# A change to a kernel

A Trainium2 kernel in Tile. Each change is traced through the code before it is run; then its result is given, and at the end why.

## The inputs

From the reference program:

~~~python
D_MODEL = 1024
BATCH = 1
SEQ = 512
DEPTH = 2
HEAD_DIM = 64
A_Q_HEADS = 8
A_KV_HEADS = 2
A_GROUP = A_Q_HEADS // A_KV_HEADS
WINDOW = 128
BLOCK = 128
ROPE_THETA = 500000.0
ROPE_DIM = HEAD_DIM // 4
A_WIDTH = A_Q_HEADS * HEAD_DIM
KV_WIDTH = A_KV_HEADS * HEAD_DIM
B_GROUPS = 8
B_GROUP_DIM = 64
B_WIDTH = B_GROUPS * B_GROUP_DIM
CHUNK = 128
EVEN_IN_WIDTH = A_WIDTH + 2 * KV_WIDTH + 2 * B_WIDTH
EVEN_MIX_WIDTH = A_WIDTH + B_WIDTH
POOL_WINDOWS = (2, 4, 8, 16)
POOL_GROUPS = len(POOL_WINDOWS)
POOL_WIDTH = D_MODEL
POOL_GROUP_DIM = POOL_WIDTH // POOL_GROUPS
MEM_LEN = 256
X_HEADS = 4
X_HEAD_DIM = D_MODEL // X_HEADS
N_EXPERTS = 16
N_EXPERT_GROUPS = 4
EXPERTS_PER_GROUP = N_EXPERTS // N_EXPERT_GROUPS
TOP_K = 2
D_EXPERT = D_MODEL // 2
ALPHA = (2.0 * DEPTH) ** 0.25
BETA = (8.0 * DEPTH) ** -0.25
LN_EPS = 1e-5
kernel_name = "hybrid_swa_sgu_pool_memxattn_groupmoe"
~~~

The reference program's inputs, by name, type and shape:

~~~text
x: float32 [1, 512, 1024]
mem: float32 [1, 256, 1024]
positions: int32 [1, 512]
router_w: float32 [1024, 16]
router_bias: float32 [16]
l0_w_in: float32 [1024, 1792]
l0_sinks: float32 [8]
l0_sgu_ln_g: float32 [512]
l0_sgu_ln_b: float32 [512]
l0_sgu_w: float32 [8, 128, 128]
l0_sgu_b: float32 [8, 128]
l0_w_out: float32 [1024, 1024]
l0_ln1_g: float32 [1024]
l0_ln1_b: float32 [1024]
l0_xq: float32 [1024, 1024]
l0_xkv: float32 [1024, 2048]
l0_xo: float32 [1024, 1024]
l0_ln2_g: float32 [1024]
l0_ln2_b: float32 [1024]
l0_e_gate: float32 [16, 1024, 512]
l0_e_up: float32 [16, 1024, 512]
l0_e_down: float32 [16, 512, 1024]
l0_ln3_g: float32 [1024]
l0_ln3_b: float32 [1024]
l1_w_in: float32 [1024, 1024]
l1_pool_w: float32 [4, 256, 256]
l1_pool_scale: float32 [1024]
l1_w_out: float32 [1024, 1024]
l1_ln1_g: float32 [1024]
l1_ln1_b: float32 [1024]
l1_xq: float32 [1024, 1024]
l1_xkv: float32 [1024, 2048]
l1_xo: float32 [1024, 1024]
l1_ln2_g: float32 [1024]
l1_ln2_b: float32 [1024]
l1_e_gate: float32 [16, 1024, 512]
l1_e_up: float32 [16, 1024, 512]
l1_e_down: float32 [16, 512, 1024]
l1_ln3_g: float32 [1024]
l1_ln3_b: float32 [1024]
~~~

## The kernel

This version passes the check below. Parts that the changes do not touch are left out, as marked.

~~~python
import math
from contextlib import ExitStack
import concourse.bass as bass
import concourse.tile as tile
from concourse import mybir
from concourse._compat import with_exitstack
from concourse.bass import ds
from concourse.masks import make_identity
F32 = mybir.dt.float32
F32R = mybir.dt.float32r
BF = mybir.dt.bfloat16
I32 = mybir.dt.int32
AF = mybir.ActivationFunctionType
ALU = mybir.AluOpType
AX = mybir.AxisListType
ENG = mybir.EngineType
PSUM = bass.MemoryType.PSUM
DRAM = bass.MemoryType.DRAM
D = 1024
KC = D // 128
SEQ = 512
NT = SEQ // 128
MEM = 256
NE = 16
DE = 512
ALPHA = 4.0 ** 0.25
EPS = 1e-5
NEG = -1.0e30
LOW = -3.0e38
SKIP = 8192
UNITS = 44
MM_BANKS = 4
DEPTH = 4
MOE_DEPTH = {"l0_": 25, "l1_": 29}
SHARED = [None, None, False, False]
STAT1 = "VVVA"
BIAS1 = "PPPV"
TURN_AT = 9
V_BEFORE = 1
POOLED = (2,)
PLOOK = 1
NORM_FROM = 4
IN_FLIGHT = 4
GATE_DEPTH = {"l0_": 26, "l1_": 33}
LAST_AHEAD = 1
POOL_W_SPLITS = 2
XO_DEPTH = {"l0_": 18, "l1_": 22}
END_DEPTH = 8
LOOK = 3
MOE_LOOK = 3
SPLIT_AT = 3
ORDER = mybir.DependencyInfo(mybir.DependencyClass.Sync, mybir.DependencyReason.DATA)
INV_FREQ = [1.0, 0.1939227432012558, 0.03760603070259094, 0.007292664609849453,
            0.0014142135623842478, 0.00027424818236552154, 5.3182957344688475e-05,
            1.0313385246263351e-05]
def two_pi_parts():
    parts, rest = [], 2.0 * math.pi
    for _ in range(3):
        m, e = math.frexp(rest)
        p = math.ldexp(math.floor(m * 256.0), e - 8)
        parts.append(p)
        rest -= p
    return parts + [rest]
def dram_rows(ap, n):
    return bass.AP(tensor=ap.tensor, offset=ap.offset, ap=[[0, 128], [1, n]])
@with_exitstack
def kernel_body(ctx: ExitStack, tc: tile.TileContext, I, out, stop=None):
    nc = tc.nc
    pool = lambda name, bufs, **kw: ctx.enter_context(tc.tile_pool(name=name, bufs=bufs, **kw))
    consts = pool("consts", 1)
    units = pool("units", UNITS)
# ... lines 72 to 76 left out
    vec = nc.vector
    mm = nc.tensor.matmul
    transpose = nc.tensor.transpose
    def unit(shape, dt=F32, name="u"):
        return units.tile(shape, dt, name=name, tag="u")
    def mmt(name="mm"):
        return mmp.tile([128, 512], F32, name=name, tag="mm")
    def tpt(name="tp"):
        return tpp.tile([128, 4, 128], F32, name=name, tag="tp")
    def sm(shape, dt=F32, name="sm", bufs=None):
        bufs = bufs or (1 if name[:2] in ("r_", "r4", "r1", "o_") else 2)
        return small.tile(shape, dt, name=name, tag=name, bufs=bufs)
    def tok(t):
        return slice(t * 128, (t + 1) * 128)
    class Stream:
        def __init__(self):
            self.specs, self.span = [], {}
            self.on_pool = set()
            self.raw, self.ready = {}, {}
            self.loaded = self.split = 0
            self.depth, self.look = DEPTH, LOOK
            self.after, self.loads = None, []
            self.limit = self.last_ahead = 1 << 30
        def plan(self, key, w):
            k, n = w.shape
            a = 1024 // n
            first = len(self.specs)
            for i in range(0, k // 128, a):
                self.specs.append((w[i * 128:(i + a) * 128].rearrange("(j p) n -> p j n", p=128), a, n))
            self.span[key] = (first, len(self.specs))
        def pump(self, upto):
            while self.loaded < min(upto, self.limit, len(self.specs)):
                ap, a, n = self.specs[self.loaded]
                raw = unit([128, a, n], name="raw")
                self.last = nc.sync.dma_start(raw, ap)
                self.loads.append(self.last)
                for other in [self.after] + self.loads[-1 - IN_FLIGHT:-IN_FLIGHT]:
                    if other is not None:
                        tc.add_manual_dep(self.last.ins, other.ins.name, ORDER, reason="urgent transfers go first")
                self.after = None
                self.raw[self.loaded] = raw
                self.loaded += 1
        def prepare(self, upto):
            while self.split < min(upto, len(self.specs)):
                i = self.split
                self.pump(i + 1 + self.depth)
                raw = self.raw.pop(i)
                _, a, n = self.specs[i]
                hi = unit([128, a, n], F32R, name="whi")
                first = act(hi, raw, AF.Copy)
                lo = unit([128, a, n], F32R, name="wlo")
                eng = nc.gpsimd if i in self.on_pool else vec
                self.last_split = [first, eng.tensor_sub(lo, raw, hi.bitcast(F32))]
                self.ready[i] = (a, hi, lo)
                self.split += 1
        def take(self, key):
            return Taken(self, *self.span[key])
    class Taken:
        def __init__(self, stream, first, end):
            self.stream, self.first, self.end = stream, first, end
        def __getitem__(self, k):
            st = self.stream
            i = self.first + k // st.specs[self.first][1]
            st.prepare(max(i + 1, min(i + 1 + st.look, st.last_ahead)))
            a, hi, lo = st.ready[i]
            return hi[:, k % a], lo[:, k % a]
    W = Stream()
    halves = lambda key, w, c0=0: [W.plan((key, n), w[:, c0 + n * 512:c0 + (n + 1) * 512]) for n in range(2)]
    def plan():
        w_in = I["l0_w_in"]
        W.plan("q", w_in[:, 0:512])
        W.plan("kv", w_in[:, 512:768])
        W.plan("bv", w_in[:, 1280:1792])
        W.plan("bu", w_in[:, 768:1280])
        halves("l0_k", I["l0_xkv"])
        for p in ("l0_", "l1_"):
            if p == "l1_":
                halves("l1_v", I["l1_xkv"], D)
                W.plan(("w_in", 1), I["l1_w_in"][:, 512:])
                W.plan(("w_in", 0), I["l1_w_in"][:, :512])
                W.plan("pool_w", I["l1_pool_w"].rearrange("g c d -> (g c) d"))
            halves(p + "w_out", I[p + "w_out"])
            halves(p + "xq", I[p + "xq"])
            if p == "l0_":
                halves("l0_v", I["l0_xkv"], D)
            halves(p + "xo", I[p + "xo"])
            if p == "l0_":
                halves("l1_k", I["l1_xkv"])
            wg, wu, wd = I[p + "e_gate"], I[p + "e_up"], I[p + "e_down"]
            W.plan((p, "g", 0), wg[0])
            W.plan((p, "u", 0), wu[0])
            for e in range(NE):
                if e + 1 < NE:
                    W.plan((p, "g", e + 1), wg[e + 1])
                W.plan((p, "d", e), wd[e])
                if e + 1 < NE:
                    W.plan((p, "u", e + 1), wu[e + 1])
    plan()
    first, end = W.span["pool_w"]
    W.on_pool.update(range(first, first + POOL_W_SPLITS))
    ident = consts.tile([128, 128], F32, name="ident")
    make_identity(nc, ident)
    X = []
    for t in range(NT):
        x = consts.tile([128, D], F32, name=f"x{t}")
        nc.sync.dma_start(x, I["x"][0, tok(t)])
        X.append(x)
        W.pump(t + 1)
    half_neg = consts.tile([128, 16], F32, name="half_neg")
    vec.memset(half_neg, -0.5)
    class Split:
        def __init__(self, n=SEQ, name="xT"):
            self.per = 1024 // n
            self.h = [unit([128, self.per, n], F32R, name + "h") for _ in range(KC // self.per)]
            self.l = [unit([128, self.per, n], F32R, name + "l") for _ in range(KC // self.per)]
        def hi(self, k, s=slice(None)):
            return self.h[k // self.per][:, k % self.per, s]
        def lo(self, k, s=slice(None)):
            return self.l[k // self.per][:, k % self.per, s]
    class SplitHalves:
        def __init__(self, name):
            self.h, self.l = ([[unit([128, 4, 256], F32R, name + i) for _ in range(2)] for _ in range(2)] for i in "hl")
        def at(self, part, k, s):
            half, a = s.start // 256, s.start % 256
            return part[half][k // 4][:, k % 4, a:a + s.stop - s.start]
        def hi(self, k, s):
            return self.at(self.h, k, s)
        def lo(self, k, s):
            return self.at(self.l, k, s)
    def split_to(hi, lo, src):
        act(hi, src, AF.Copy)
        vec.tensor_sub(lo, src, hi.bitcast(F32))
    def transpose_split(rows, dst, t, chunks=range(KC)):
        s = tok(t)
        step = min(dst.per, 4)
        for c0 in chunks[::4]:
            tp = tpt()
            for j in range(4):
                transpose(tp[:, j], rows(c0 + j), ident)
            for j in range(0, 4, step):
                i, o = (c0 + j) // dst.per, (c0 + j) % dst.per
                split_to(dst.h[i][:, o:o + step, s], dst.l[i][:, o:o + step, s], tp[:, j:j + step])
    def x_rows(t):
        return lambda c: X[t][:, c * 128:(c + 1) * 128]
    def turn_x(xT, t):
        transpose_split(x_rows(t), xT, t)
        yield
    def mm3(ps, sh, sl, mh, ml, first, last):
        mm(ps, sh, mh, start=first, stop=False)
        mm(ps, sh, ml, start=False, stop=False)
        return mm(ps, sl, mh, start=False, stop=last)
    def rows_together(xT, w, n, evac):
        acc = [mmt() for _ in range(NT)]
        for k in range(KC):
            h, l = w[k]
            for t in range(NT):
                mm3(acc[t][:, :n], xT.hi(k, tok(t)), xT.lo(k, tok(t)), h, l, k == 0, k == KC - 1)
        for t in range(NT):
            evac(t, acc[t][:, :n])
    def rows_of_tile(xT, w, n, t):
        ps = mmt()[:, :n]
        for k in range(KC):
            h, l = w[k]
            mm3(ps, xT.hi(k, tok(t)), xT.lo(k, tok(t)), h, l, k == 0, k == KC - 1)
        return ps
    def cols(xT, w, evac):
        acc = [mmt() for _ in range(4)]
# ... lines 244 to 254 left out
    def all_cols(xT, w, evac, chunks=range(4)):
        acc = {m: mmt() for m in chunks}
        for k in range(KC):
            h, l = w[k]
            for m in chunks:
                s = tok(m)
                mm3(acc[m], h[:, s], l[:, s], xT.hi(k), xT.lo(k), k == 0, k == KC - 1)
        for m in chunks:
            evac(m, acc[m])
    class Norm:
        def __init__(self, g, b):
            self.g = unit([128, D], name="ln_g")
            nc.gpsimd.dma_start(self.g, dram_rows(g, D))
            self.b = unit([128, D], name="ln_b")
            nc.gpsimd.dma_start(self.b, dram_rows(b, D))
            self.st = {}
        def residual(self, t, n, ps):
            xs = X[t][:, n * 512:(n + 1) * 512]
            vec.scalar_tensor_tensor(xs, xs, ALPHA, ps, op0=ALU.mult, op1=ALU.add)
            self.stats_of(t, n, xs)
        def rs_of(self, var, scale=1.0):
            rs = sm([128, 2], name="ln_rs", bufs=4)
            vec.tensor_scalar(rs[:, 0:1], var, scale, EPS, op0=ALU.mult, op1=ALU.add)
            nc.gpsimd.tensor_tensor(rs[:, 1:2], rs[:, 0:1], half_neg[:, 0:1], op=ALU.pow)
            return rs[:, 1:2]
        def stats_of(self, t, n, src):
            if t not in self.st:
                self.st[t] = sm([128, 2, 6], name="ln_st", bufs=5)
            vec.bn_stats(self.st[t][:, n], src)
        def norm(self, t, src=None, on_pool=False):
            mv = sm([128, 2], name="ln_mv", bufs=4)
            vec.bn_aggr(mv, self.st[t])
            self.apply(t, src or [X[t]], mv[:, 0:1], ALU.subtract, self.rs_of(mv[:, 1:2]), on_pool)
        def shared_norm(self, t, src=None, on_pool=False):
            src = src or [X[t]]
            mv = sm([128, 6], name="ln_sums", bufs=4)
            junk = unit([128, D], name="junk")
            c = D // len(src)
            for n, a in enumerate(src):
                act(junk[:, :c], a, AF.Copy, accum_out=mv[:, n:n + 1])
            if len(src) == 2:
                vec.tensor_tensor(mv[:, 0:1], mv[:, 0:1], mv[:, 1:2], op=ALU.add)
            vec.tensor_scalar_mul(mv[:, 2:3], mv[:, 0:1], -1.0 / D)
            for n, a in enumerate(src):
                act(junk[:, :c], a, AF.Square, bias=mv[:, 2:3], accum_out=mv[:, 3 + n:4 + n])
            if len(src) == 2:
                vec.tensor_tensor(mv[:, 3:4], mv[:, 3:4], mv[:, 4:5], op=ALU.add)
            self.apply(t, src, mv[:, 2:3], ALU.add, self.rs_of(mv[:, 3:4], 1.0 / D), on_pool)
        def apply(self, t, src, mean, op, rs, on_pool):
            x, c = X[t], D // len(src)
            for n, a in enumerate(src):
                s = slice(n * c, (n + 1) * c)
                vec.scalar_tensor_tensor(x[:, s], a, mean, self.g[:, s], op0=op, op1=ALU.mult)
            if on_pool:
                act(x, x, AF.Copy, scale=rs)
                nc.gpsimd.tensor_tensor(x, x, self.b, op=ALU.add)
            else:
                vec.scalar_tensor_tensor(x, x, rs, self.b, op0=ALU.mult, op1=ALU.add)
    def project_and_norm(xT, key, ln, then, fill=iter(())):
        rows_together(xT, W.take((key, 0)), 512, lambda t, ps: ln.residual(t, 0, ps))
        w = W.take((key, 1))
        live = []
        def advance():
            for g in list(live):
                if next(g, live) is live:
                    live.remove(g)
        for t in range(NT):
            ln.residual(t, 1, rows_of_tile(xT, w, 512, t))
            ln.norm(t)
            advance()
            live.append(then(t))
        while live:
            next(fill, None)
            advance()
    def mem_split():
        mT = Split(MEM, "memT")
        for t in range(2):
            rows = unit([128, D], name="mem")
            nc.gpsimd.dma_start(rows, I["mem"][0, tok(t)])
            transpose_split(lambda c: rows[:, c * 128:(c + 1) * 128], mT, t)
        return mT
    def mem_keys(key, mT, kT):
        for n in range(2):
            w = W.take((key, n))
            for m in range(4):
                ps = mmt()[:, :MEM]
                s = tok(m)
                for k in range(KC):
                    h, l = w[k]
                    mm3(ps, h[:, s], l[:, s], mT.hi(k), mT.lo(k), k == 0, k == KC - 1)
                act(kT[n][:, m], ps, AF.Copy)
                yield
    def mem_values(key, mT, v):
        for n in range(2):
            w = W.take((key, n))
            for t in range(2):
                act(v[t][:, n * 512:(n + 1) * 512], rows_of_tile(mT, w, 512, t), AF.Copy)
                yield
    def steps(gen, n):
        for _ in range(n):
            next(gen, None)
    def rope_tables():
        pos_i = sm([128, NT], I32, name="pos_i", bufs=1)
        nc.gpsimd.dma_start(pos_i, I["positions"][0].rearrange("(t p) -> p t", p=128))
        pos = sm([128, NT], name="pos", bufs=1)
        vec.tensor_copy(pos, pos_i)
        inv = sm([128, 8], name="inv", bufs=1)
        for j, f in enumerate(INV_FREQ):
            nc.gpsimd.memset(inv[:, j:j + 1], f)
        ang = sm([128, NT, 8], name="ang", bufs=1)
        vec.tensor_tensor(ang, pos[:, :, None].to_broadcast([128, NT, 8]),
                          inv[:, None, :].to_broadcast([128, NT, 8]), op=ALU.mult)
        magic = 12582912.0
        cs = []
        for name, quarter in (("cos", 0.25), ("sin", 0.0)):
            n = sm([128, NT, 8], name="turns")
            vec.tensor_scalar(n, ang, 1.0 / (2.0 * math.pi), quarter, op0=ALU.mult, op1=ALU.add)
            vec.tensor_scalar_add(n, n, magic)
            vec.tensor_scalar_add(n, n, -magic)
            r = sm([128, NT, 8], name="angle")
            src = ang
            for p in two_pi_parts():
                vec.scalar_tensor_tensor(r, n, -p, src, op0=ALU.mult, op1=ALU.add)
                src = r
            if quarter:
                vec.tensor_scalar_add(r, r, math.pi / 2.0)
            vec.tensor_scalar(r, r, 3.1415925, -3.1415925, op0=ALU.min, op1=ALU.max)
            o = consts.tile([128, NT, 2, 8], F32, name=name)
# ... lines 383 to 386 left out
    def even_mixer(xT):
        qr = [unit([128, 2, 512], name="q") for _ in range(2)]
        kv = unit([128, NT, 256], name="kv")
        w = W.take("q")
        W.look = 0
        acc = [mmt() for _ in range(NT)]
        def products(t, i):
            for k in range(2 * i, 2 * i + 2):
                mm3(acc[t], xT.hi(k, tok(t)), xT.lo(k, tok(t)), *w[k], k == 0, k == KC - 1)
        with tc.manual_schedule(engines={ENG.PE, ENG.Activation, ENG.DVE}):
            transpose_split(x_rows(0), xT, 0)
# ... lines 398 to 407 left out
        W.look = LOOK
        for t in range(NT):
            act(qr[t // 2][:, t % 2], acc[t], AF.Copy)
        setup = ExitStack()
        for i in W.last_split:
            setup.enter_context(tc.issue_after(i.ins))
        cos, sin = rope_tables()
        sk8 = consts.tile([128, 8], F32, name="sinks8")
        nc.gpsimd.dma_start(sk8, dram_rows(I["l0_sinks"], 8))
        sk = consts.tile([128, 2, 4], F32, name="sinks")
# ... lines 418 to 422 left out
        mask = consts.tile([128, 256], F32, name="band")
# ... lines 424 to 455 left out
        def scores(b, g):
# ... lines 457 to 459 left out
            S = unit([128, 4, 256], name="S")
# ... lines 461 to 481 left out
        def values(b, g, S, den):
            blocks = [b - 1, b] if b else [b]
            nb = len(blocks)
            PT = unit([128, 4, 2, 128], name="PT")
# ... lines 486 to 505 left out
        def dense():
            for key, dst in (("bv", bv), ("bu", bu)):
                w = W.take(key)
                for t in range(NT):
                    act(dst[t // 2][:, t % 2], rows_of_tile(xT, w, 512, t), AF.Gelu_apprx_tanh)
                    yield
# ... lines 512 to 514 left out
        bs = consts.tile([128, 8], F32, name="sgu_b")
        nc.gpsimd.dma_start(bs, I["l0_sgu_b"].rearrange("g t -> t g"))
        per_group = lambda a: a[:, :, None].to_broadcast([128, 8, 64])
        def gate_norm(t):
# ... lines 519 to 531 left out
            vec.tensor_tensor(v2, v2, gbt[:, 0], op=ALU.mult)
            vec.tensor_tensor(v2, v2, gbt[:, 1], op=ALU.add)
        def gate_mix(t):
            v2, u2 = bv[t // 2][:, t % 2], bu[t // 2][:, t % 2]
            v3 = v2.rearrange("p (g c) -> p g c", g=8)
            ps = mmt()
            for g in range(8):
                mm(ps[:, g * 64:(g + 1) * 64], wsT[:, g], v3[:, g], start=True, stop=True)
            vec.tensor_tensor(v3, ps.rearrange("p (g c) -> p g c", g=8), per_group(bs), op=ALU.add)
            vec.tensor_tensor(u2, u2, v2, op=ALU.mult)
        fill = dense()
        pend = None
        rotate(0)
        for b in range(NT):
            if b + 1 < NT:
                rotate(b + 1)
            for g in range(2):
                s = scores(b, g)
                steps(fill, 1)
                if pend:
                    values(*pend)
# ... lines 553 to 558 left out
        nc.gpsimd.dma_start(ws, I["l0_sgu_w"].rearrange("g t s -> t g s"))
        nc.gpsimd.affine_select(ws, ws, pattern=[[0, 8], [-1, 128]], base=0, channel_multiplier=1,
                                compare_op=ALU.is_ge, fill=0.0)
        wsT = unit([128, 8, 128], name="sgu_wT")
        for q in range(2):
            tp = tpt()
            for j in range(4):
                transpose(tp[:, j], ws[:, 4 * q + j], ident)
            act(wsT[:, 4 * q:4 * q + 4], tp, AF.Copy)
        memT = mem_split()
        mem_kT = [unit([128, 4, MEM], name="mkT") for _ in range(2)]
        fill = mem_keys("l0_k", memT, mem_kT)
        values(*pend)
        mT = Split(name="mixT")
        for t in range(NT):
            gate_mix(t)
            transpose_split(lambda c: mixA[t // 2][:, t % 2, c * 128:(c + 1) * 128], mT, t, range(4))
            steps(fill, 1)
            transpose_split(lambda c: bu[t // 2][:, t % 2, (c - 4) * 128:(c - 3) * 128], mT, t, range(4, 8))
        steps(fill, 9)
        return mT, memT, mem_kT
    def odd_mixer(xT, done):
        inv = consts.tile([128, 16], F32, name="inv_count")
        for j in range(16):
            nc.gpsimd.memset(inv[:, j:j + 1], 1.0 / (j + 1))
        psc = consts.tile([128, KC], F32, name="pool_scale")
        nc.gpsimd.dma_start(psc, I["l1_pool_scale"].rearrange("(c p) -> p c", p=128))
        pT = Split(name="poolT")
        def pooled(g, h):
            win = 2 << g
            src, sh = h, 1
            eng = nc.gpsimd if g in POOLED else vec
            bufs = [unit([128, 2, SEQ], name="sums") for _ in range(min(g + 1, 2))]
            while sh < win:
                d = bufs[0] if src is not bufs[0] else bufs[1]
                eng.tensor_copy(d[:, :, :sh], src[:, :, :sh])
                eng.tensor_tensor(d[:, :, sh:], src[:, :, sh:], src[:, :, :SEQ - sh], op=ALU.add)
                src, sh = d, 2 * sh
            edge = src[:, :, :win - 1]
            vec.tensor_tensor(edge, edge, inv[:, None, :win - 1].to_broadcast([128, 2, win - 1]), op=ALU.mult)
            vec.tensor_tensor(edge, edge, h[:, :, :win - 1], op=ALU.subtract)
            rest = src[:, :, win - 1:]
            vec.scalar_tensor_tensor(rest, rest, 1.0 / win, h[:, :, win - 1:], op0=ALU.mult, op1=ALU.subtract)
            split_to(pT.h[g], pT.l[g], src)
        hT = {g: unit([128, 2, SEQ], name="hT") for g in (2, 3, 0, 1)}
        evac = lambda n: lambda m, ps: act(hT[2 * n + m // 2][:, m % 2], ps, AF.Copy)
        yield from cols(xT, W.take(("w_in", 1)), evac(1))
        W.prepare(W.span[("w_in", 0)][1])
        pooled(3, hT[3])
        pooled(2, hT[2])
        w = W.take(("w_in", 0))
        for g in (1, 0):
            all_cols(xT, w, evac(0), (2 * g, 2 * g + 1))
            pooled(g, hT[g])
        W.look = PLOOK
        w = W.take("pool_w")
        mT = Split(name="mapT")
        for g in (3, 2, 1, 0):
            for m in range(2):
                ps = mmt()
                for k in range(2):
                    h, l = w[2 * g + k]
                    mm3(ps, h[:, tok(m)], l[:, tok(m)], pT.hi(2 * g + k), pT.lo(2 * g + k), k == 0, k == 1)
                c = 2 * g + m
                act(mT.hi(c), ps, AF.Copy, scale=psc[:, c:c + 1])
                vec.scalar_tensor_tensor(mT.lo(c), ps, psc[:, c:c + 1], mT.hi(c).bitcast(F32),
                                         op0=ALU.mult, op1=ALU.subtract)
        W.look = LOOK
        done.append(mT)
    def pair(name):
        return [unit([128, 2, SEQ], F32R, name=name + i) for i in "hl"]
    def halves_of(x, shape, name):
        hi, lo = (unit(shape, F32R, name=name + i) for i in "hl")
        split_to(hi, lo, x)
        return hi, lo
    def queries(xT, key, kT, qT):
        for n in range(2):
            def evac(m, ps):
                hi, lo = qT[2 * n + m // 2]
                split_to(hi[:, m % 2], lo[:, m % 2], ps)
            if n:
                kT[:] = [halves_of(k, [128, 4, MEM], "xk") for k in kT]
                all_cols(xT, W.take((key, n)), evac)
            else:
                qT += [pair("xqT") for _ in range(4)]
                yield from cols(xT, W.take((key, n)), evac)
    def cross_attention(qT, kT, v, fill):
        PT = [pair("xPT") for _ in range(4)]
        def scores(t):
            S = unit([128, 4, MEM], name="xS")
            m = sm([128, 4], name="x_m")
            nm = sm([128, 4], name="x_nm")
            den = sm([128, 2, 4], name="x_den")
            s = tok(t)
            for hp in range(2):
                ps = mmt().rearrange("p (h k) -> p h k", h=2)
                for i in range(2):
                    h = 2 * hp + i
                    for j in range(2):
                        c = 2 * h + j
                        (qh, ql), (kh, kl) = qT[h], kT[c // 4]
                        mm3(ps[:, i], qh[:, j, s], ql[:, j, s], kh[:, c % 4], kl[:, c % 4], j == 0, j == 1)
                hs = slice(2 * hp, 2 * hp + 2)
                vec.tensor_reduce(m[:, hs], ps, axis=AX.X, op=ALU.max)
# ... lines 663 to 671 left out
        def turn(t, S):
            for hp in range(2):
                tp = tpt()
                for i in range(2):
                    for k in range(2):
                        transpose(tp[:, 2 * i + k], S[:, 2 * hp + i, k * 128:(k + 1) * 128], ident)
                for i in range(2):
                    hi, lo = PT[2 * hp + i]
                    split_to(hi[:, :, tok(t)], lo[:, :, tok(t)], tp[:, 2 * i:2 * i + 2])
        oT = SplitHalves("oT")
        def mix(half):
            ts = slice(half * 256, half * 256 + 256)
            for c in range(KC):
                h, j = c // 2, c % 2
                s = slice(c * 128, (c + 1) * 128)
                ps = mmt()[:, :256]
                for k in range(2):
                    mm3(ps, vs[k][0][:, s], vs[k][1][:, s], PT[h][0][:, k, ts], PT[h][1][:, k, ts], k == 0, k == 1)
                split_to(oT.hi(c, ts), oT.lo(c, ts), ps)
# ... lines 691 to 705 left out
    class Tables:
        def __init__(self):
            self.w = consts.tile([128, KC, NE], F32, name="router_w")
            nc.gpsimd.dma_start(self.w, I["router_w"].rearrange("(k p) e -> p k e", p=128))
            self.b = consts.tile([128, NE], F32, name="router_b")
            nc.gpsimd.dma_start(self.b, dram_rows(I["router_bias"], NE))
            small_ints = dict(allow_small_or_imprecise_dtypes=True)
            self.slot = consts.tile([128, 128], F32, name="slot")
            nc.gpsimd.iota(self.slot, pattern=[[1, 128]], base=1, channel_multiplier=0, **small_ints)
            self.desc = consts.tile([128, NE], F32, name="desc")
            nc.gpsimd.iota(self.desc, pattern=[[-1, NE]], base=NE, channel_multiplier=0, **small_ints)
            self.ones = consts.tile([128, 128], BF, name="ones_b")
            nc.gpsimd.memset(self.ones, 1.0)
            self.upto = consts.tile([128, 128], BF, name="upto")
            nc.gpsimd.affine_select(self.upto, self.ones, pattern=[[1, 128]], base=0, channel_multiplier=-1,
                                    compare_op=ALU.is_ge, fill=0.0)
            self.tok = consts.tile([128, NT, NE, 5], BF, name="tokv")
            f = consts.tile([128, 2, NT], F32, name="tokf")
# ... lines 724 to 727 left out
    class Router:
        def __init__(self, p, tb):
            self.p, self.tb = p, tb
            self.x_dram = dram.tile([SEQ, D], F32, name=p + "x")
            self.y_dram = dram.tile([SEQ, D], F32, name=p + "y")
            self.lg = sm([128, NT, NE], name="r_lg")
            self.idx = sm([128, NE], I32, name="r_idx")
            self.ws = sm([128, NE], name="r_ws")
            self.mk = sm([128, NT, NE], BF, name="r_mk")
            self.pos = sm([128, NT, NE], name="r_pos")
# ... lines 738 to 810 left out
        def weights(self):
            tt = vec.tensor_tensor
            wt, den = self.ex, sm([128, NT], name="r4_den")
            tt(wt, wt, self.mk, op=ALU.mult)
            vec.tensor_reduce(den, wt, axis=AX.X, op=ALU.add)
            vec.reciprocal(den, den)
            tt(wt, wt, den[:, :, None].to_broadcast([128, NT, NE]), op=ALU.mult)
            for i in range(3):
                part = self.tb.tok[:, :, :, 2 + i]
                vec.tensor_copy(part, wt)
                if i < 2:
                    tt(wt, wt, part, op=ALU.subtract)
        def largest(self):
            tot = tpt("tot")[:, 0, :NE]
            for t in range(NT):
                mm(tot, self.tb.ones, self.mk[:, t], start=t == 0, stop=t == NT - 1)
            most = sm([128, 1], name="r_most")
            vec.tensor_reduce(most, tot, axis=AX.X, op=ALU.max)
            self.most = sm([128, 1], I32, name="r_mosti")
            vec.tensor_copy(self.most, most)
        def one_hot(self, pos):
            oh = sm([128, NT, 128], BF, name="r_oh", bufs=2)
            vec.tensor_tensor(oh, self.tb.slot[:, None, :].to_broadcast([128, NT, 128]),
                              pos.to_broadcast([128, NT, 128]), op=ALU.is_equal)
            return oh
        def slots_to_tokens(self, e):
            oh = unit([128, NT, 128], name="oh")
            vec.tensor_tensor(oh, self.tb.slot[:, None, :].to_broadcast([128, NT, 128]),
                              self.pos[:, :, e:e + 1].to_broadcast([128, NT, 128]), op=ALU.is_equal)
            tp = tpt()
            for t in range(NT):
                transpose(tp[:, t], oh[:, t], ident)
            back = unit([128, NT, 128], F32R, name="back")
            act(back, tp, AF.Copy)
            return back
        def sums(self, ps, oh, table, a, b):
            for t in range(NT):
                mm(ps[:, a:b], oh[:, t], table[:, t, a:b], start=t == 0, stop=t == NT - 1)
        def set_rows(self, idx, ps):
            row = sm([128, NE], name="r_row")[:, :idx.shape[1]]
            vec.tensor_reduce(row, ps[:, :, 0:2], axis=AX.X, op=ALU.add)
            vec.tensor_scalar_add(idx, row, float(SKIP))
        def set_weights(self, ws, ps):
            vec.tensor_reduce(ws, ps[:, :, 2:5], axis=AX.X, op=ALU.add)
        def index(self, es, between=None):
            n = len(es)
            s = slice(es[0], es[0] + n)
            ps = tpt("idx").rearrange("p a b -> p (a b)")[:, :8 * n].rearrange("p (e c) -> p e c", c=8)
            ohs = []
            for i, e in enumerate(es):
                ohs.append(self.one_hot(self.pos[:, :, e:e + 1]))
                self.sums(ps[:, i], ohs[-1], self.tb.tok[:, :, e], 0, 2 if between else 5)
            self.set_rows(self.idx[:, s], ps)
            if between:
                between()
                for i, e in enumerate(es):
                    self.sums(ps[:, i], ohs[i], self.tb.tok[:, :, e], 2, 5)
            self.set_weights(self.ws[:, s], ps)
        def fetch(self, xg, idx):
            return nc.gpsimd.indirect_dma_start(
                out=xg, out_offset=None, in_=self.x_dram[:],
                in_offset=bass.IndirectOffsetOnAxis(ap=idx, axis=0), bounds_check=SEQ - 1, oob_is_err=False)
        def store(self, ye, idx):
            return nc.gpsimd.indirect_dma_start(
                out=self.y_dram[:], out_offset=bass.IndirectOffsetOnAxis(ap=idx, axis=0),
                in_=ye, in_offset=None, bounds_check=SEQ - 1, oob_is_err=False, compute_op=ALU.add)
    def expert_rows(w, xT, between=None):
        ps = mmt()
        for k in range(KC):
            mm3(ps, xT.hi(k), xT.lo(k), *w[k], k == 0, k == KC - 1)
            if k == SPLIT_AT and between:
                between()
        return ps
    def moe(r, before_gate, keep):
        p, tb = r.p, r.tb
        groups = {0: [0], 1: [1], 2: [2], 3: [3, 4], 5: [5, 6, 7], 8: list(range(8, 16))}
        def fetch(e):
            if e < NE:
                return r.fetch(X[e % NT], r.idx[:, e:e + 1])
        def turned(e):
            xT = Split(128, "xgT")
            transpose_split(lambda c: X[e % NT][:, c * 128:(c + 1) * 128], xT, 0)
            return xT
        def second():
            W.after = fetch(1)
            r.weights()
            r.largest()
        def begin():
            fetch(0)
            r.index(groups[1], second)
        W.pump(W.split + GATE_DEPTH[p])
        r.index(groups[0], begin)
        xT = turned(0)
        before_gate()
        if p == "l0_":
            W.limit = W.span[("l1_v", 1)][1]
        g_ps = expert_rows(W.take((p, "g", 0)), xT)
        r.index(groups[2])
        fetch(2)
        u_ps = expert_rows(W.take((p, "u", 0)), xT)
        nxt = turned(1)
        for e in range(NE):
            W.depth = max(MOE_DEPTH[p] - e, END_DEPTH)
            if e == NE - 1 and not keep:
                ln = Norm(I[p + "ln3_g"], I[p + "ln3_b"])
            if e == TURN_AT and keep:
                r.back = r.slots_to_tokens(NE - 1)
            h = unit([128, DE], name="h")
            act(h, g_ps, AF.Silu)
            mul = vec.tensor_tensor(h, h, u_ps, op=ALU.mult)
            hT = unit([128, 2, 4, 128], F32R, name="hT")
            def turn_h():
                tp = tpt()
                for j in range(4):
                    transpose(tp[:, j], h[:, j * 128:(j + 1) * 128], ident)
                split_to(hT[:, 0], hT[:, 1], tp)
            if e + 1 < NE:
                g_ps = expert_rows(W.take((p, "g", e + 1)), nxt, turn_h)
            else:
                W.last_ahead = 1 << 30
                turn_h()
            w = W.take((p, "d", e))
            acc = [mmt() for _ in range(2)]
            half = lambda n: slice(n * 512, (n + 1) * 512)
            scale = r.ws[:, e:e + 1]
            def product(n, k):
                return mm3(acc[n], hT[:, 0, k], hT[:, 1, k], w[k][0][:, half(n)], w[k][1][:, half(n)], k == 0, k == 3)
            if e + 1 < NE or not keep:
                ye = unit([128, D], name="ye")
# ... lines 940 to 942 left out
                for n in range(2):
                    if n and e == NE - 1:
                        vec.tensor_scalar_mul(ye[:, half(n)], acc[n], scale)
                    else:
                        ev = act(ye[:, half(n)], acc[n], AF.Copy, scale=scale)
                st = r.store(ye, r.idx[:, e:e + 1])
                r.last = [mul, end, ev, st]
                if e == NE - 1:
                    W.after = st
                if e == NE - 2 and keep:
                    ln = Norm(I[p + "ln3_g"], I[p + "ln3_b"])
                    for t in range(NT):
                        nc.gpsimd.dma_start(X[t], r.y_dram[tok(t)])
            else:
                r.yh, r.yl = (unit([128, 2, 512], F32R, name="ye" + i) for i in "hl")
                for n in range(2):
                    for k in range(4):
                        end = product(n, k)
                    ev = act(r.yh[:, n], acc[n], AF.Copy, scale=scale)
                    lo = vec.scalar_tensor_tensor(r.yl[:, n], acc[n], scale, r.yh[:, n].bitcast(F32),
                                                  op0=ALU.mult, op1=ALU.subtract)
                r.last = [mul, end, ev, lo, st]
            if e + 1 < NE:
                if e + 3 in groups:
# ... lines 967 to 970 left out
                def turn_x():
                    nonlocal nxt
                    nxt = turned(e + 2)
# ... lines 974 to 976 left out
        return ln
    def overflow(r, keep):
        p, tb = r.p, r.tb
        wg, wu, wd = I[p + "e_gate"], I[p + "e_up"], I[p + "e_down"]
        with ExitStack() as after:
            for i in [W.last] + r.last:
                after.enter_context(tc.issue_after(i.ins))
            most = nc.values_load(r.most[0:1, 0:1], min_val=0, max_val=SEQ,
                                  skip_runtime_bounds_check_because="a count of tokens")
        with tc.If(most > 128):
            with tc.For_i(1, NT, 1):
                vec.tensor_scalar_add(r.pos, r.pos, -128.0)
                with tc.For_i(0, NE, 1) as e:
                    oh = r.one_hot(r.pos[:, :, ds(e, 1)])
                    tv = sm([128, NT, 5], BF, name="o_tv")
                    vec.tensor_copy(tv, tb.tok[:, :, ds(e, 1)].rearrange("p t e c -> p t (e c)"))
                    ps = tpt("idx")[:, 0, :5]
                    r.sums(ps, oh, tv, 0, 5)
                    idx = sm([128, 1], I32, name="o_idx")
# ... lines 996 to 999 left out
                    r.fetch(xg, idx)
                    xT = unit([128, KC, 128], name="rxT")
                    for q in range(2):
                        tp = tpt()
                        for j in range(4):
                            transpose(tp[:, j], xg[:, (4 * q + j) * 128:(4 * q + j + 1) * 128], ident)
                        act(xT[:, 4 * q:4 * q + 4], tp, AF.Copy)
                    acc = []
                    for w in (wg, wu):
                        ps = mmt()
                        for i in range(4):
                            raw = unit([128, 2, 512], name="raw")
                            nc.sync.dma_start(raw, w[ds(e, 1), i * 256:(i + 1) * 256].rearrange(
                                "e (j p) n -> p (e j) n", p=128))
                            for j in range(2):
                                k = 2 * i + j
                                mm(ps, xT[:, k], raw[:, j], start=k == 0, stop=k == KC - 1)
                        acc.append(ps)
                    h = unit([128, DE], name="h")
                    act(h, acc[0], AF.Silu)
                    vec.tensor_tensor(h, h, acc[1], op=ALU.mult)
                    hT = unit([128, 4, 128], name="hT")
                    tp = tpt()
                    for j in range(4):
                        transpose(tp[:, j], h[:, j * 128:(j + 1) * 128], ident)
                    act(hT, tp, AF.Copy)
                    ye = unit([128, D], name="ye")
                    acc = [mmt() for _ in range(2)]
                    for k in range(4):
                        raw = unit([128, D], name="raw")
                        nc.sync.dma_start(raw, wd[ds(e, 1), k * 128:(k + 1) * 128].rearrange("e p n -> p (e n)"))
                        for n in range(2):
                            mm(acc[n], hT[:, k], raw[:, n * 512:(n + 1) * 512], start=k == 0, stop=k == 3)
                    for n in range(2):
                        act(ye[:, n * 512:(n + 1) * 512], acc[n], AF.Copy, scale=ws)
                    r.store(ye, idx)
            if keep:
                for t in range(NT):
                    nc.sync.dma_start(X[t], r.y_dram[tok(t)])
    def combine(r, ln, then):
        for t in range(NT):
            W.after = nc.scalar.dma_start(X[t], r.y_dram[tok(t)])
        W.limit = len(W.specs)
        for t in range(NT):
            if SHARED[t] is None:
                for n in range(2):
                    ln.stats_of(t, n, X[t][:, n * 512:(n + 1) * 512])
                ln.norm(t)
            else:
                ln.shared_norm(t)
            then(t)
    def combine_last(r, ln):
        for t in range(NT):
            ps = [tpt().rearrange("p a b -> p (a b)") for _ in range(2)] if t < 2 else [mmt() for _ in range(2)]
            for n in range(2):
                mm(ps[n], ident, X[t][:, n * 512:(n + 1) * 512], start=True, stop=False)
                mm(ps[n], r.back[:, t], r.yh[:, n], start=False, stop=False)
                mm(ps[n], r.back[:, t], r.yl[:, n], start=False, stop=True)
            if STAT1[t] == "V":
                for n in range(2):
                    ln.stats_of(t, n, ps[n])
                ln.norm(t, ps, BIAS1[t] == "P")
            else:
                ln.shared_norm(t, ps, BIAS1[t] == "P")
            nc.sync.dma_start(out[0, tok(t)], X[t])
    def finish():
        for t in range(NT):
            nc.sync.dma_start(out[0, tok(t)], X[t])
    def norm(p, i):
        return Norm(I[f"{p}ln{i}_g"], I[f"{p}ln{i}_b"])
    xT = Split()
    tb = None
    for layer in range(2):
        p = f"l{layer}_"
        if layer == 0:
            mT, memT, kT = even_mixer(xT)
            v = [unit([128, D], name="v") for _ in range(2)]
            vfill = mem_values("l0_v", memT, v)
        else:
            steps(mix, 9)
            mT = mixed[0]
        ln = norm(p, 1)
        x1T = Split(name="x1T")
        qT = []
        ask = queries(x1T, p + "xq", kT, qT)
        project_and_norm(mT, p + "w_out", ln, lambda t: turn_x(x1T, t), ask)
        steps(ask, 9)
        if stop == p + "ln1":
            return finish()
        oT = cross_attention(qT, kT, v, vfill)
        ln = norm(p, 2)
        if layer == 0:
            tb = Tables()
        r = Router(p, tb)
        W.depth = XO_DEPTH[p]
        kfill = iter(())
        if layer == 0:
            kT = [unit([128, 4, MEM], name="mkT") for _ in range(2)]
            kfill = mem_keys("l1_k", memT, kT)
        project_and_norm(oT, p + "xo", ln, r.tile_in, kfill)
        if stop == p + "ln2":
            return finish()
        W.depth, W.look = MOE_DEPTH[p], MOE_LOOK
        if layer == 0:
            ln = moe(r, lambda: steps(kfill, 9), False)
            v = [unit([128, D], name="v") for _ in range(2)]
            vfill = mem_values("l1_v", memT, v)
        else:
            ln = moe(r, lambda: None, True)
        W.depth, W.look = DEPTH, LOOK
        if layer == 0:
            steps(vfill, V_BEFORE)
            overflow(r, False)
            xT = Split()
            mixed = []
            mix = odd_mixer(xT, mixed)
            def then(t):
                transpose_split(x_rows(t), xT, t)
                if t == 1:
                    steps(vfill, 9)
                    steps(mix, 1)
            combine(r, ln, then)
            if stop == p + "ln3":
                return finish()
        else:
            overflow(r, True)
            combine_last(r, ln)
_INS = ["x", "mem", "positions", "router_w", "router_bias",
        "l0_w_in", "l0_sinks", "l0_sgu_ln_g", "l0_sgu_ln_b", "l0_sgu_w", "l0_sgu_b", "l0_w_out",
        "l0_ln1_g", "l0_ln1_b", "l0_xq", "l0_xkv", "l0_xo", "l0_ln2_g", "l0_ln2_b",
        "l0_e_gate", "l0_e_up", "l0_e_down", "l0_ln3_g", "l0_ln3_b",
        "l1_w_in", "l1_pool_w", "l1_pool_scale", "l1_w_out",
        "l1_ln1_g", "l1_ln1_b", "l1_xq", "l1_xkv", "l1_xo", "l1_ln2_g", "l1_ln2_b",
        "l1_e_gate", "l1_e_up", "l1_e_down", "l1_ln3_g", "l1_ln3_b"]
_OUTS = [((1, 512, 1024), 'float32')]
def kernel(**inputs):
    import numpy as _np
    import concourse.bacc as _bacc
    import concourse.tile as _tile
    from concourse import mybir as _mybir
    from concourse.bass_utils import run_bass_kernel_spmd as _run
    nc = _bacc.Bacc("TRN2", target_bir_lowering=False, num_devices=1)
    arrays, args = {}, {}
    for name in _INS:
        a = _np.ascontiguousarray(inputs[name])
        arrays[f"in_{name}_dram"] = a
        args[name] = nc.dram_tensor(f"in_{name}_dram", a.shape, _mybir.dt.from_np(a.dtype), kind="ExternalInput").ap()
    outs = []
    for i, (shape, dtype) in enumerate(_OUTS):
        dt = _mybir.dt.from_np(_np.dtype(dtype))
        outs.append(nc.dram_tensor(f"out_{i}_dram", shape, dt, kind="ExternalOutput").ap())
    with _tile.TileContext(nc) as tc:
        kernel_body(tc, args, outs[0])
    r = _run(nc, [arrays], core_ids=[0])
    got = tuple(r.results[0][f"out_{i}_dram"] for i in range(len(_OUTS)))
    return got[0]
~~~

## The check

Each version is built for the chip and then run in the instruction-level simulator with its race detector on. The run must end, and the outputs must be finite and agree with the reference within bounds. A version can fail by a data race, a semaphore race, a deadlock, NaN or inf, wrong values, a read of memory that it has not written, or a refusal by the build. The simulator fills memory that was never written with NaN and refuses most reads of bytes that still belong to an earlier tile. Tile gives a tile its slot at its first write; tiles of one tag take their slots in the order in which the code first writes them, while other ready work may be reordered; a deadlock over slots is found when the kernel is built. The race detector takes semaphore waits and drains, with what follows from them, as order. Queue order serves between TensorE's matmuls and transposes, except in the row-tile case below; on another engine it does not order a compute instruction's write after an earlier compute instruction's read, whatever the distance. It also counts as data races, when nothing orders them, two engines on one PSUM bank and 32-partition quadrant, reads included; two matmuls from different row tiles of one tiling mode into one bank and quadrant; and two Pool instructions in which different Q7 cores both read or both write the same 16 partitions, the cores being counted from each operand's start partition. A wait on an engine's compute instruction covers its earlier compute instructions. Most reads of SBUF or PSUM bytes last written under another tensor's name are refused, padding included.

## Change 1, to the kernel above

~~~diff
--- before.py
+++ after.py
@@ -151,9 +151,10 @@
         halves("l0_k", I["l0_xkv"])
         for p in ("l0_", "l1_"):
             if p == "l1_":
-                halves("l1_v", I["l1_xkv"], D)
+                W.plan(("l1_v", 0), I["l1_xkv"][:, D:D + 512])
                 W.plan(("w_in", 1), I["l1_w_in"][:, 512:])
                 W.plan(("w_in", 0), I["l1_w_in"][:, :512])
+                W.plan(("l1_v", 1), I["l1_xkv"][:, D + 512:])
                 W.plan("pool_w", I["l1_pool_w"].rearrange("g c d -> (g c) d"))
             halves(p + "w_out", I[p + "w_out"])
             halves(p + "xq", I[p + "xq"])
@@ -350,6 +351,19 @@
             for t in range(2):
                 act(v[t][:, n * 512:(n + 1) * 512], rows_of_tile(mT, w, 512, t), AF.Copy)
                 yield
+    def mem_values_late(key, mT, v):
+        w = W.take((key, 0))
+        for t in range(2):
+            act(v[t][:, :512], rows_of_tile(mT, w, 512, t), AF.Copy)
+            yield
+        w = W.take((key, 1))
+        acc = [mmt() for _ in range(2)]
+        for k in range(KC):
+            for t in range(2):
+                mm3(acc[t], mT.hi(k, tok(t)), mT.lo(k, tok(t)), *w[k], k == 0, k == KC - 1)
+        for t in range(2):
+            act(v[t][:, 512:], acc[t], AF.Copy)
+        yield
     def steps(gen, n):
         for _ in range(n):
             next(gen, None)
@@ -577,7 +591,7 @@
             transpose_split(lambda c: bu[t // 2][:, t % 2, (c - 4) * 128:(c - 3) * 128], mT, t, range(4, 8))
         steps(fill, 9)
         return mT, memT, mem_kT
-    def odd_mixer(xT, done):
+    def odd_mixer(xT, done, fill):
         inv = consts.tile([128, 16], F32, name="inv_count")
         for j in range(16):
             nc.gpsimd.memset(inv[:, j:j + 1], 1.0 / (j + 1))
@@ -610,6 +624,7 @@
         for g in (1, 0):
             all_cols(xT, w, evac(0), (2 * g, 2 * g + 1))
             pooled(g, hT[g])
+        steps(fill, 9)
         W.look = PLOOK
         w = W.take("pool_w")
         mT = Split(name="mapT")
@@ -902,8 +917,6 @@
         r.index(groups[0], begin)
         xT = turned(0)
         before_gate()
-        if p == "l0_":
-            W.limit = W.span[("l1_v", 1)][1]
         g_ps = expert_rows(W.take((p, "g", 0)), xT)
         r.index(groups[2])
         fetch(2)
@@ -1036,18 +1049,27 @@
             if keep:
                 for t in range(NT):
                     nc.sync.dma_start(X[t], r.y_dram[tok(t)])
-    def combine(r, ln, then):
+    def combine(r, ln, then, fill):
         for t in range(NT):
-            W.after = nc.scalar.dma_start(X[t], r.y_dram[tok(t)])
-        W.limit = len(W.specs)
-        for t in range(NT):
+            ps = [tpt().rearrange("p a b -> p (a b)") for _ in range(2)]
+            for n in range(2):
+                mm(ps[n], r.back[:, t], r.yh[:, n], start=True, stop=False)
+                mm(ps[n], r.back[:, t], r.yl[:, n], start=False, stop=True)
+            for n in range(2):
+                xs = X[t][:, n * 512:(n + 1) * 512]
+                vec.tensor_tensor(xs, xs, ps[n], op=ALU.add)
+                if SHARED[t] is None:
+                    ln.stats_of(t, n, xs)
             if SHARED[t] is None:
-                for n in range(2):
-                    ln.stats_of(t, n, X[t][:, n * 512:(n + 1) * 512])
                 ln.norm(t)
             else:
                 ln.shared_norm(t)
-            then(t)
+            if t == 1:
+                steps(fill, 1)
+                then(0)
+                then(1)
+            elif t > 1:
+                then(t)
     def combine_last(r, ln):
         for t in range(NT):
             ps = [tpt().rearrange("p a b -> p (a b)") for _ in range(2)] if t < 2 else [mmt() for _ in range(2)]
@@ -1101,24 +1123,23 @@
             return finish()
         W.depth, W.look = MOE_DEPTH[p], MOE_LOOK
         if layer == 0:
-            ln = moe(r, lambda: steps(kfill, 9), False)
+            ln = moe(r, lambda: steps(kfill, 9), True)
             v = [unit([128, D], name="v") for _ in range(2)]
-            vfill = mem_values("l1_v", memT, v)
+            vfill = mem_values_late("l1_v", memT, v)
         else:
             ln = moe(r, lambda: None, True)
         W.depth, W.look = DEPTH, LOOK
         if layer == 0:
             steps(vfill, V_BEFORE)
-            overflow(r, False)
+            overflow(r, True)
             xT = Split()
             mixed = []
-            mix = odd_mixer(xT, mixed)
+            mix = odd_mixer(xT, mixed, vfill)
             def then(t):
                 transpose_split(x_rows(t), xT, t)
                 if t == 1:
-                    steps(vfill, 9)
                     steps(mix, 1)
-            combine(r, ln, then)
+            combine(r, ln, then, vfill)
             if stop == p + "ln3":
                 return finish()
         else:
~~~

### Trace

1. The diff, hunk by hunk.
- `plan`: `("l1_v", 1)` moves behind `("w_in", 0)`; stream indices shift, tag "u".
- `mem_values_late`: new; two yields for half 0, then two "mm" tiles, writes `v[t][:, 512:]`.
- `odd_mixer`: gains `fill` and `steps(fill, 9)` before `pool_w`.
- `moe`: the `W.limit` line for "l0_" is removed.
- `combine`: the `y_dram` loads and the limit reset go; matmuls on `r.back`, `r.yh`, `r.yl` into two "tp" tiles, a VectorE add into `X[t]`; `then(0)` is delayed.
- Main loop: layer 0 calls `moe` and `overflow` with `keep=True`; `vfill` is passed on.

2. Left out: sizes of the pools after `units` (lines 72 to 76), `cols`, parts of `moe`, `overflow`, `tile_in`, and the use of `v` in `cross_attention`.

3. Does the stream order match the order of use? A 512-wide weight has `a = 1024 // 512 = 2`, so 4 specs per key. With B the first spec after layer 0's experts: `("l1_v",0)` is B..B+3, `("w_in",1)` B+4..B+7, `("w_in",0)` B+8..B+11, `("l1_v",1)` B+12..B+15, `pool_w` (1024×256, a = 4) B+16..B+17. Uses run: `steps(vfill, 1)` (t = 0, half 0); `steps(fill, 1)` in `combine` (t = 1, half 0); `steps(mix, 1)` takes `("w_in",1)`; then `("w_in",0)`; `steps(fill, 9)` takes `("l1_v",1)`; then `pool_w`. The order is ascending. `fill` is another generator than the running `mix`, so nothing is re-entered. `W.on_pool` follows `W.span["pool_w"]`.

4. Is `v` complete before layer 1 reads it? Columns :512 come from the two early steps, columns 512: from the third resume, inside `steps(mix, 9)`, ahead of `cross_attention`. Each `acc[t]` is its own [128, 512] fp32 bank, with `start` at k = 0 and `stop` at k = 7; `mT.hi(k, tok(t))` for t = 0, 1 stays within MEM = 256. All of `v` is written once.

5. Values under `keep=True` in layer 0. Experts 0..14 take the branch `e + 1 < NE` and `r.store` into `y_dram`. At e = 14 the four loads `dma_start(X[t], r.y_dram[tok(t)])` follow store 14, ordered by Tile on the `y_dram` tile. Expert 15's rows came through `X[15 % 4] = X[3]`, turned by `turned(e + 2)` in trip 13, before trip 14 overwrites `X[3]`. At e = 15 the scaled result goes to `r.yh`, `r.yl`. At e = 9 `r.back[:, t]` is the transpose of the one-hot [token, slot], so [slot, token], and `back.T @ (yh + yl)` gives each token its slot's row. Adding that to `X[t]` equals what the removed store 15 and reload gave. `r.back` is built before `overflow` shifts `r.pos`, and the `if keep:` reload inside the `If` refreshes `X`.

6. PSUM in `combine`. Two "tp" tiles are written by TensorE, three columns of code later read by `vec.tensor_tensor(xs, xs, ps[n])`: one SBUF input, one PSUM input, fp32, legal on VectorE. Each [128, 512] view is 2 KiB, one bank, opened by `start=True`. Both tiles die at the adds, and neither add needs a later "tp" tile, so `then` finds slots.

7. "mm" banks. `then(1)` runs `steps(mix, 1)`, where `cols` declares `acc = [mmt() for _ in range(4)]`, equal to MM_BANKS = 4, and stays suspended. Does anything ask for "mm" before `steps(mix, 9)`? `steps(fill, 1)` comes before `then(0)`, and its tile is freed by its `act`. Trips t = 2, 3 use only `tpt()`. In `odd_mixer` the late pair follows the `evac` of `all_cols`. No "mm" cycle arises.

8. What went with `W.limit`? `pump` stopped at `min(upto, self.limit, ...)`, so before the change no load beyond B+7 was issued until `combine`. Now only depth bounds it. At e = 15, `W.depth = max(25 - 15, 8) = 10`. The key ("d", 15) is 512×1024, a = 1, specs B-4..B-1. With look 3, `w[3]` calls `prepare(B+3)`, whose last trip i = B+2 calls `pump(B+13)`. Raw tiles B+3..B+12 are live: 10, against 5 (B+3..B+7) before. The removed ScalarE loads also take their `W.after` edge along, which only ordered transfers.

9. Tag "u" at the `If`. `steps(vfill, 1)` with look 3: k = 7 gives i = B+3 and `prepare(B+7)`; the pump bound B+11 is already passed. Live across `overflow`, with a later reader:
- split B..B+3: 8, read again by `steps(fill, 1)`;
- split B+4..B+6: 6;
- raw B+7..B+12: 6;
- `memT` (per = 4): 4, now read in `odd_mixer`;
- `kT` 2, `v[0]` 1, `ln.g` and `ln.b` 2, `back` 1, `yh` and `yl` 2.
The total is 32 of 44. Before it was 14 + 1 + 4 + 2 + 1 + 2 = 24.

10. Does the `If` body fit in 12? The block is scheduled as one unit. In code order: `xg` and `xT` (2), raws that each die after two matmuls, `h`, `hT`, `ye`, four raws. Each tile's readers precede or need only a few later tiles; the forced peak is about 4. It fits.

11. `combine`. At t = 1 the fill step calls `prepare(B+7)` again, a no-op, writes `v[1]` (+1) and frees 8 splits: 25. `then(0)` writes `xT`, `Split()` with per = 2, 8 units: 33. `cols` reading up to k = 7 would reach `prepare(B+11)`: four splits add 8 and free 4 raws, and `pump(B+15)` adds 2 raws: 39. One `junk` at t = 2, 3 gives 40, below 44. After t = 3 `back`, `yh`, `yl` and `ln` free 5: at most 34.

12. `odd_mixer` peak. `hT[2]`, `hT[3]` add 2 and the eight `("w_in",1)` splits die: 28. `prepare(B+12)` adds 2 with one raw in and one out: 30. `pooled(3)` and `pooled(2)` hold 2 sums each in passing and leave 4 `pT` while freeing 2 `hT`: 32. `all_cols` with `("w_in",0)` reaches `prepare(B+15)`: three splits add 6, raws balance: 38. `hT[1]` and two sums give 41, and `pT` 2 more give at most 43, counted as if nothing had died by then; `hT[1]` dies at its last subtraction. After it 40 remain. For g = 0, `hT[0]` gives 41, after which `xT` and the `("w_in",0)` splits die: 16 freed. The peak is 43 at worst, one under 44.

13. Inside `moe`, layer 0 at depth 25: `back` is held from e = 9, when depth has fallen to 16, and `ln` from e = 14, at depth 11. Those 3 units arrive after 9 and 14 raws have been given up. At e = 15 the count is 10 raws, up to 14 splits, `memT` 4, `kT` 2, `back` 1, `ln` 2, `h`, `hT`, `yh`, `yl`: at most about 37.

14. Weighing. Values, PSUM use and write-before-read close in steps 4 to 7. The one open risk is a slot deadlock on tag "u", tightest at `pooled(1, hT[1])` with at most 43 of `UNITS = 44`, partly dependent on the unseen `cols`. The riskiest new access is the add of `ps[n]` into `X[t]`, closed by the reload `dma_start(X[t], r.y_dram[tok(t)])` at e = 14 and the `start=True` matmul. A pass is expected, with a deadlock at build second.

Verdict before the run: it passes the check (chance of passing: 70 in 100).

### Result

The version deadlocked.

~~~text
DeadlockException: Deadlock detected!
Tile xg_7032 (needed by I-6991, BassTileConditionalBlock from kernel.py::999) is waiting for a slot of tag 'u' of pool 'units' (bufs=44); only 32 of that tag's slots are held (by back_5795, ln_b_6820, ln_g_6818, memTh_1308, memTh_1309, memTl_1310, memTl_1311, mkT_3104, mkT_3105, raw_6839, raw_6882, raw_6888, raw_6897, raw_6906, raw_6915, v_6940, whi_6899, whi_6908, whi_6917, whi_6943, whi_6953, whi_6963, whi_6973, wlo_6901, wlo_6910, wlo_6919, wlo_6945, wlo_6955, wlo_6965, wlo_6975, yeh_6876, yel_6877), but this control-flow block can't start until as many are free as its body uses.
If the tiles on a line above must be live at the same time, raise bufs= for their tag or give some of them another tag.
  line 1172, in kernel: with _tile.TileContext(nc) as tc:
~~~

## Trying a fix

The message holds 32 of 44 slots of tag "u", as step 9 counted, leaving 12. The block starts only when all that its body uses are free. Step 10 replaced that need by a peak of about 4. The body names xg, xT, eight gate/up raws, h, hT, ye and four down raws, likely up to 17. Removing the "l0_" `W.limit` line lets raws B+8 to B+12 load besides B+7: six held. Before the change 24 were held. Restoring only B+8 removes five raws, leaving 27, because back, yeh and yel are new and must live. A repair should return to 24: limit loads at B+8, and use look 0 in the early value step, so three split pairs become three raws. Look and limit return after the block. Loads and splits can wait; the other tiles cannot.

~~~diff
--- before.py
+++ after.py
@@ -918,4 +918,6 @@
         xT = turned(0)
         before_gate()
+        if p == "l0_":
+            W.limit = W.span[("w_in", 1)][1]
         g_ps = expert_rows(W.take((p, "g", 0)), xT)
         r.index(groups[2])
@@ -1051,4 +1053,5 @@
                     nc.sync.dma_start(X[t], r.y_dram[tok(t)])
     def combine(r, ln, then, fill):
+        W.limit = len(W.specs)
         for t in range(NT):
             ps = [tpt().rearrange("p a b -> p (a b)") for _ in range(2)]
@@ -1131,6 +1134,8 @@
         W.depth, W.look = DEPTH, LOOK
         if layer == 0:
+            W.look = 0
             steps(vfill, V_BEFORE)
             overflow(r, True)
+            W.look = LOOK
             xT = Split()
             mixed = []
~~~

At the block, four split pairs and four raws give 12; memT 4, kT 2, v 1, ln 2, back 1 and yeh, yel 2 bring 24, as before the change, so 20 are free for the same body. Every requested split lies below B+8, and the limit is lifted before look 3 passes it. The remaining risk is later: combine reaches about 40 and `pooled(1, hT[1])` at most 43 of 44, with `cols` unseen. That fits, narrowly. Chance of passing: 80 in 100.

The patched version passed the check.

The run confirms that the block finds enough free slots once fewer raws and splits are held; it does not confirm the demand of 17, which guesses at left-out lines, and the patched version was not run on a chip. The patch cures the fault for the check, giving up loads past B+7 and three early splits. "the other tiles cannot" is false: `v` could wait with `steps(vfill, V_BEFORE)`. The look hunk was not tested alone.

## Why change 1 failed

The rule comes from the message: here the control-flow block starts only when as many slots of tag "u" are free as its body uses. Tiles whose remaining readers must come after the block cannot give theirs up first. In the original kernel `W.limit = W.span[("l1_v", 1)][1]` left one `raw` in flight there, and 20 slots stayed free. The deadlock is found at build.

On a chip. The build stops while the instructions are being ordered, so no program exists and nothing reaches a chip.

The trace in hindsight. Step 10 went wrong: "Each tile's readers precede or need only a few later tiles; the forced peak is about 4. It fits." It assumed without checking that the block's tiles take and return slots one by one, as in straight-line code, although the same step noted that the block is scheduled as one unit.

Step 9's total was right, and its figure for the original kernel showed the margin that the `W.limit` line of step 8 had kept.

Step 14 was therefore wrong in naming `pooled(1, hT[1])` the tightest place. The patched version keeps those lines and builds; the count of 43 is not shown by any run. Step 6's "three columns of code later" means nothing; the read is the `vec.tensor_tensor` in the next loop.

To carry over. When a change removes a prefetch limit or keeps more tiles alive across a `tc.If`, count every tile of the tag that the block's body allocates, static loops unrolled, and compare that number with `bufs` minus the tiles that must stay held across the block. If the number fits, the block can start. The two runs show only that this body needs more than 12 slots and at most 20. A peak that assumes each tile gives up its slot before the next one takes it is not enough: by the message, the block can't start until as many are free as its body uses.
